# A change to a kernel

A Trainium2 kernel in raw Bass. Each change is traced through the code before it is run; then its result is given, and at the end why.

## The inputs

From the reference program:

~~~python
D_MODEL = 1024
BATCH = 1
SEQ = 256
DEPTH = 2
N_BRANCH = 4
BRANCH_WIDTH = 256
Q_BLOCK = 128
EPS = 1e-6
NEG_BIG = -1e30
DSA_HEADS = 4
DSA_HEAD_DIM = 64
DSA_Q_LATENT = 128
DSA_KV_LATENT = 128
IDX_HEADS = 8
IDX_DIM = 32
TOPK_MAX = 256
RWKV_HEADS = 4
RWKV_HEAD_DIM = 64
RWKV_LORA_W = 64
RWKV_LORA_A = 64
RWKV_LORA_G = 128
RWKV_GN_EPS = 64e-5
MLSTM_HEADS = 4
MLSTM_QK_DIM = 32
MLSTM_V_DIM = 64
MLSTM_CHUNK = 64
CONV_WIDTH = 4
GATE_SOFTCAP = 15.0
FOX_HEADS = 4
FOX_HEAD_DIM = 64
D_FF_DENSE = 2816
N_EXPERTS = 8
TOP_K_EXPERTS = 2
D_FF_EXPERT = 3584
N_DENSE_LAYERS = (DEPTH + 1) // 2
N_MOE_LAYERS = DEPTH // 2
DSA_SPLITS = (DSA_Q_LATENT, DSA_KV_LATENT, IDX_DIM, IDX_HEADS)
RWKV_WIDTH = RWKV_HEADS * RWKV_HEAD_DIM
RWKV_SPLITS = (RWKV_WIDTH, RWKV_WIDTH, RWKV_WIDTH, RWKV_LORA_W, RWKV_LORA_A, RWKV_LORA_G)
FOX_SPLITS = (FOX_HEADS * FOX_HEAD_DIM,) * 3 + (FOX_HEADS,)
GATE_SPLITS = (D_MODEL,) * N_BRANCH
D_IN = sum(GROUP_SPLITS)
~~~

The reference program's inputs, by name, type and shape:

~~~text
x: float32 [1, 256, 1024]
norm_mix_g: float32 [2, 1024]
w_in: float32 [2, 1024, 6964]
dsa_g_cq: float32 [2, 128]
dsa_g_ckv: float32 [2, 128]
dsa_g_kidx: float32 [2, 32]
dsa_w_uq: float32 [2, 128, 4, 128]
dsa_w_qidx: float32 [2, 128, 8, 32]
dsa_w_uv: float32 [2, 4, 128, 64]
rwkv_mu: float32 [2, 1024]
rwkv_w0: float32 [2, 256]
rwkv_w_up: float32 [2, 64, 256]
rwkv_a0: float32 [2, 256]
rwkv_a_up: float32 [2, 64, 256]
rwkv_g_up: float32 [2, 128, 256]
rwkv_k_k: float32 [2, 256]
rwkv_k_a: float32 [2, 256]
rwkv_r_k: float32 [2, 4, 64]
rwkv_ln_g: float32 [2, 256]
rwkv_ln_b: float32 [2, 256]
mlstm_conv_w: float32 [2, 4, 256]
mlstm_conv_b: float32 [2, 256]
mlstm_b_i: float32 [2, 4]
mlstm_b_f: float32 [2, 4]
mlstm_norm_g: float32 [2, 256]
fox_b_f: float32 [2, 4]
w_branch: float32 [2, 4, 256, 1024]
w_out: float32 [2, 1024, 1024]
norm_ffn_g: float32 [2, 1024]
ffn_w1: float32 [1, 1024, 2816]
ffn_w3: float32 [1, 1024, 2816]
ffn_w2: float32 [1, 2816, 1024]
moe_router: float32 [1, 1024, 8]
moe_w1: float32 [1, 8, 1024, 3584]
moe_w3: float32 [1, 8, 1024, 3584]
moe_w2: float32 [1, 8, 3584, 1024]
final_norm_g: float32 [1024]
~~~

## The kernel

This version passes the check below. Parts that the changes do not touch are left out, as marked.

~~~python
import numpy as np
# ... lines 2 to 7 stand in the diff
P = 128
D = 1024
T = 256
TT = T // P
KC = D // P
LAYERS = 2
FF_DENSE = 2816
FF_EXPERT = 3584
EXPERTS = 8
# ... lines 17 to 77 left out
        elif s in GROUPS or s.startswith("out"):
# ... lines 79 to 91 left out
RING = 6
PIECE = 2048
MIX_PIECES = sum(2 if (s in GROUPS or s.startswith("out")) else 1 if s.startswith("br") else 0 for s in SCHEDULE)
DENSE_BLOCKS = FF_DENSE // P
DENSE_GROUPS = -(-DENSE_BLOCKS // 4)
DENSE_PIECES = 4 * DENSE_GROUPS + DENSE_BLOCKS // 2
EXP_GROUPS = FF_EXPERT // 512
EXP_BLOCKS = FF_EXPERT // P
EXP_PIECES = 4 * EXP_GROUPS + EXP_BLOCKS // 2
FIRST_DENSE = MIX_PIECES
# ... lines 102 to 107 stand in the diff
        out[name] = (at, n)
        at += n
    return out, at
CONST, N_CONST = _columns([("ident", 128), ("pair_ones", 128), ("pair_mean", 128), ("negtri", 128), ("masks", 256),
                           ("level", 768), ("ident64", 64), ("reset", 256), ("ones", 256), ("before", 128),
                           ("iota", 256), ("pick", 8), ("eps", 1), ("gn_eps", 1), ("one", 1), ("is_f", 1), ("is_i", 1)])
SMALL, N_SMALL = _columns([("w_uq", 512), ("w_qidx", 256), ("w_uv", 256), ("wa_up", 256), ("g_up", 256), ("router", 64),
                           ("g_mix", 8), ("g_ffn", 8), ("mu", 8), ("w0", 2), ("a0", 2), ("k_k", 2), ("k_a", 2), ("r_k", 2),
                           ("ln_g", 2), ("ln_b", 2), ("conv_w", 8), ("conv_b", 2), ("gate_b", 1)])
ROW, N_ROW = _columns([("g_cq", 128), ("g_ckv", 128), ("g_kidx", 32), ("ml_g", 256)])
def constants():
    c = np.zeros((P, N_CONST), np.float32)
    i, j = np.arange(P)[:, None], np.arange(P)[None, :]
    def put(name, value):
        at, n = CONST[name]
# ... lines 123 to 145 left out
def build(nc, x_in, stream, small_in, row_in, const_in, final_in, out):
    sems = {}
    def sem(name):
        if name not in sems:
            sems[name] = nc.alloc_semaphore(name)
        return sems[name]
    def sb(name, shape):
        return nc.alloc_sbuf_tensor(name, shape, F32)
# ... lines 154 to 167 stand in the diff
        return const[:, at:at + n]
    def s_(l, name):
        at, n = SMALL[name]
        return small[l][:, at:at + n]
    def r_(l, name):
        at, n = ROW[name]
        return row[l][:, at:at + n]
    top = [0]
    def area(*shape):
        n = int(np.prod(shape))
        a = arena[:, top[0]:top[0] + n]
        top[0] += n
        assert top[0] <= ARENA, top[0]
        if len(shape) == 2:
            a = a.rearrange("p (a b) -> p a b", a=shape[0])
        if len(shape) == 3:
            a = a.rearrange("p (a b c) -> p a b c", a=shape[0], b=shape[1])
        if len(shape) == 4:
            a = a.rearrange("p (a b c d) -> p a b c d", a=shape[0], b=shape[1], c=shape[2])
        return a
# ... lines 188 to 218 left out
    top[0] = shared
# ... lines 220 to 235 left out
    Zm = area(8, T)
    bon = area(2, T)
    Ys, Yc, Yq = Wf, t0, cml
# ... lines 239 to 249 stand in the diff
    yexp = area(D)
    rank = area(TT, EXPERTS + 1)
    took = area(TT, EXPERTS + 1)
# ... lines 253 to 261 stand in the diff
        return pb[EP_BANK[name]][:, :].rearrange("p (a b) -> p a b", a=512 // n)
    def bank(name):
        return pb[EP_BANK[name]]
    def full(eng, l, name):
        b = EP_BANK[name]
        eng.wait_ge(sem(f"bank{b}_full"), l * len(EP_IN_BANK[b]) + EP_NO[name] + 1)
    def drained(eng, l, name):
        b = EP_BANK[name]
        eng.wait_ge(sem(f"bank{b}_free"), l * len(EP_IN_BANK[b]) + EP_NO[name] + 1)
    def freed(name):
        return sem(f"bank{EP_BANK[name]}_free")
    def begin(eng, l, name):
        b = EP_BANK[name]
        before = l * len(EP_IN_BANK[b]) + EP_NO[name]
# ... lines 276 to 279 left out
    HEADS = [(h, h // 2, slice(64 * (h % 2), 64 * (h % 2) + 64)) for h in range(4)]
    def tsl(tt):
        return slice(tt * P, tt * P + P)
    ctx_block = nc.Block()
# ... lines 284 to 307 stand in the diff
        sp.wait_ge(sem("out_ready"), 1)
        sp.dma_start(out.rearrange("b (t p) d -> p (b t) d", p=P), xn[:, :, :]).then_inc(sem("out_stored"), 16)
        sp.wait_ge(sem("out_stored"), 16)
    @block.tensor
    def _(pe):
        mm = nc.tensor.matmul
        pend = [0]
        ident = c_("ident")
        def smm(o, lhsT, rhs, start, stop):
            ins = mm(o, lhsT, rhs, start=start, stop=stop)
            if pend[0]:
                ins.then_inc(sem("piece_used"), pend[0])
                pend[0] = 0
            return ins
        def arrived(n):
            pe.wait_ge(sem(f"piece{n % RING}_in"), 16 * (n // RING + 1))
        def slot(n):
            return ring[:, n % RING, :].rearrange("p (k n) -> p k n", k=4)
        def slot2(n):
            return ring[:, n % RING, :].rearrange("p (k n) -> p k n", k=2)
        nxt = [0]
        def tm_group(outs, lhs, n0, at=0, width=512):
# ... lines 330 to 335 left out
                        ins.then_inc(sem("piece_used"), 1)
            return ins
        def fm_block(o, n0, at, width, last=False):
# ... lines 339 to 343 left out
                    ins.then_inc(sem("piece_used"), 1)
# ... lines 345 to 355 left out
        def z_group(l, step):
            n0 = nxt[0]
# ... lines 358 to 373 left out
                            ins.then_inc(sem("piece_used"), 1)
# ... lines 375 to 387 left out
                            ins.then_inc(sem("piece_used"), 1)
# ... lines 389 to 417 left out
        def out_group(l, half):
            n0 = nxt[0]
# ... lines 420 to 430 left out
                        ins.then_inc(sem("piece_used"), 1)
# ... lines 432 to 591 left out
        def rw_tr(l):
            def turn(ep, src):
# ... lines 594 to 657 left out
        def rw_state(l):
# ... lines 659 to 667 left out
            for c in range(2):
                cs = slice(64 * c, 64 * c + 64)
                begin(pe, l, f"rP{c}")
                for h, blk, ps in HEADS:
                    for tt in range(TT):
                        at = (blk * 2 + tt) * 64
# ... lines 674 to 676 left out
            for c in range(2):
                cs = slice(64 * c, 64 * c + 64)
                begin(pe, l, f"rG{c}")
                for h, blk, ps in HEADS:
                    for tt in range(TT):
                        at = (blk * 2 + tt) * 64
# ... lines 683 to 722 left out
        def mixer(l):
            nxt[0] = FIRST_MIX[l]
            for step in SCHEDULE:
# ... lines 726 to 782 left out
                elif step == "rw_state":
                    rw_state(l)
                elif step == "rw_Y":
# ... lines 786 to 824 stand in the diff
        dense()
        mixer(1)
        def route():
            drained(pe, 1, "norm_ffn1")
# ... lines 829 to 836 left out
            mm(pb[5][:, E1:2 * E1], c_("ones")[:, 0:P], took[:, 0, :], start=True, stop=False)
            mm(pb[5][:, E1:2 * E1], c_("before"), took[:, 1, :], start=False, stop=True)
            mm(pb[5][:, 2 * E1:3 * E1], c_("ones")[:, 0:P], took[:, 0, :], start=True, stop=False)
            mm(pb[5][:, 2 * E1:3 * E1], c_("ones")[:, 0:P], took[:, 1, :], start=False, stop=True).then_inc(sem("ranks"), 1)
        def gather(tag):
            for b in range(2):
# ... lines 843 to 874 stand in the diff
                    if g >= 1:
                        pe.wait_ge(sem(tag + "actT"), e * EXP_GROUPS + g)
                    for j in range(4):
                        ins = nc.tensor.transpose(pb[6][:, j * P:j * P + P], act[:, g % 2, j * P:j * P + P], ident)
                    ins.then_inc(sem(tag + "turned"), 1)
                def scatter(tt):
# ... lines 881 to 888 stand in the diff
                pe.wait_ge(sem(tag + "yexp"), e + 1)
                scatter(0)
                up(1)
                turn(0)
                scatter(1)
# ... lines 894 to 919 stand in the diff
                        pe.wait_ge(sem(tag + "added"), EXPERTS * 4 + half + 1)
                    mm(pb[4 + half][:, :], pickT[:, tsl(tt)], yexp[:, half * 512:half * 512 + 512], start=True, stop=True)\
                        .then_inc(sem(tag + "scattered"), 1)
        route()
        experts("main_", FIRST_EXPERT)
        pe.wait_ge(sem("over_known"), 1)
# ... lines 926 to 932 stand in the diff
        done = [0]
        def link(ins):
            done[0] += 1
            ins.then_inc(sem("act_chain"), 1)
            act_e.wait_ge(sem("act_chain"), done[0])
        def norm_stats(l, j):
# ... lines 939 to 943 left out
            a(stat[:, 2:4], stat[:, 0:2], ACT.Sqrt, bias=c_("eps"), scale=1.0 / D).then_inc(sem("norm_std"), 1)
        def evac_hT(l, step, gains):
            for b in range(2):
                full(act_e, l, f"{step}{b}")
                for kk in range(2):
                    k = 2 * b + kk
                    ins = a(hT[:, k, :], pb[b][:, kk * T:kk * T + T], ACT.Copy, scale=gains[:, k:k + 1] if gains is not None else 1.0)
                ins.then_inc(freed(f"{step}{b}"), 1)
# ... lines 952 to 962 left out
        def evac_probsT(l, eps):
            for i, ep in enumerate(eps):
                full(act_e, l, ep)
                a(probsT[:, 4 * i:4 * i + 4, :].rearrange("p a b -> p (a b)"), bank(ep)[:, :], ACT.Copy).then_inc(freed(ep), 1)
        def step_act(l, s):
            if s == "norm_mix":
                norm_stats(l, 2 * l)
# ... lines 970 to 976 stand in the diff
                full(act_e, l, s + "a")
                a(conv_in[:, :, 3:], bank2(s + "a"), ACT.Copy).then_inc(freed(s + "a"), 1)
            elif s == "z_lat":
                full(act_e, l, s + "a")
                a(z_lat[:, 0, :], bank(s + "a")[:, :], ACT.Copy).then_inc(freed(s + "a"), 1)
            elif s == "z_mvo":
                full(act_e, l, s + "a")
                a(z_mvo[:, 0, :], bank(s + "a")[:, :], ACT.Copy).then_inc(freed(s + "a"), 1)
            elif s == "z_fox":
                full(act_e, l, s + "a")
                a(foxq, bank2(s + "a"), ACT.Copy, scale=64 ** -0.5).then_inc(freed(s + "a"), 1)
            elif s == "z_rw0":
                full(act_e, l, s + "a")
                a(Zr[:, 0:2, 1:], bank2(s + "a"), ACT.Copy).then_inc(freed(s + "a"), 1)
            elif s == "z_rw1":
                full(act_e, l, s + "a")
                a(Zr[:, 4:6, 1:], bank2(s + "a"), ACT.Copy).then_inc(freed(s + "a"), 1)
            elif s[:4] == "gate":
                b, half = int(s[4]), int(s[5])
# ... lines 996 to 1038 left out
                a(g_tmp[0:96, :], g_exp[0:96, :], ACT.Ln, bias=const[0:96, CONST["one"][0]:CONST["one"][0] + 1]).then_inc(sem("gates_ln"), 1)
# ... lines 1040 to 1088 left out
            elif s == "rw_x0":
                for i in range(2):
                    full(act_e, l, f"rX0_{i}")
                    a(X[:, 4 * i:4 * i + 4, :].rearrange("p a b -> p (a b)"), bank(f"rX0_{i}")[:, :], ACT.Copy).then_inc(freed(f"rX0_{i}"), 1)
            elif s[:4] == "rw_m" and s[4:].isdigit():
                j = int(s[4])
                for i in range(2):
                    full(act_e, l, f"rZ{j}_{i}")
                    a(Z[:, 4 * i:4 * i + 4, :].rearrange("p a b -> p (a b)"), bank(f"rZ{j}_{i}")[:, :], ACT.Copy).then_inc(freed(f"rZ{j}_{i}"), 1)
            elif s == "rw_app":
                full(act_e, l, "rLkV")
                a(ALV[:, :, 64:128], bank("rLkV")[:, :].rearrange("p (q v) -> p q v", q=8), ACT.Copy).then_inc(freed("rLkV"), 1)
                for i in range(2):
                    full(act_e, l, f"rXA{i}")
                    a(XALV[:, 4 * i:4 * i + 4, :].rearrange("p a b -> p (a b)"), bank(f"rXA{i}")[:, :], ACT.Copy).then_inc(freed(f"rXA{i}"), 1)
            elif s == "rw_Y":
                full(act_e, l, "rY")
                a(Ys.rearrange("p a b -> p (a b)"), bank("rY")[:, :], ACT.Copy).then_inc(freed("rY"), 1)
            elif s == "rw_gn":
                act_e.wait_ge(sem("rw_yc"), l + 1)
# ... lines 1109 to 1114 stand in the diff
        act_e.wait_ge(sem("small_in"), 32 * LAYERS)
        act_e.wait_ge(sem("x_in"), 16)
        for l in range(LAYERS):
# ... lines 1118 to 1157 stand in the diff
        link(ins)
        a(stat[:, 2:4], stat[:, 0:2], ACT.Sqrt, bias=c_("eps"), scale=1.0 / D).then_inc(sem("norm_std"), 1)
    @block.vector
    def _(ve):
# ... lines 1162 to 1167 left out
        def tt_(o, i0, i1, op):
            return v.tensor_tensor(o, i0, i1, op)
        def ts(o, i0, s1, op0, s2=None, op1=ALU.bypass):
# ... lines 1171 to 1176 stand in the diff
            for tt in range(TT):
                ts(xn[:, tt, :], x[:, tt, :], stat[:, 4 + tt:5 + tt], ALU.mult).then_inc(sem("normed"), 1)
        def evac_hT(l, step, gains):
            for b in range(2, 4):
                full(ve, l, f"{step}{b}")
                for kk in range(2):
                    k = 2 * b + kk
                    if gains is None:
                        ins = v.tensor_copy(hT[:, k, :], pb[b][:, kk * T:kk * T + T])
                    else:
                        ins = ts(hT[:, k, :], pb[b][:, kk * T:kk * T + T], gains[:, k:k + 1], ALU.mult)
                ins.then_inc(freed(f"{step}{b}"), 1)
        def row_max(l, eps, max_sem, nmax):
            for i, ep in enumerate(eps):
                tt = i // 2
                full(ve, l, ep)
                first = 2 * (i % 2) if ep[0] == "d" else i % 2
                step = 1 if ep[0] == "d" else 2
                at = nmax + 4 * tt + first
                v.reduce_max(stat[:, at:at + step + 1:step], bank2(ep)[:, :, 0:P * (tt + 1)], AX.X, negate=True).then_inc(sem(max_sem), 1)
# ... lines 1197 to 1205 left out
        def step_vec(l, s):
            if s == "norm_mix":
                norm_rows(2 * l)
                evac_hT(l, s, s_(l, "g_mix"))
                v.memset(conv_in[:, :, 0:3], 0.0)
# ... lines 1211 to 1217 stand in the diff
                full(ve, l, s + "b")
                link(v.tensor_copy(z_idx, bank(s + "b")[:, T:T + 80].rearrange("p (a b) -> p a b", a=TT)))
                ts(g_pre[0:96, :], bank(s + "b")[0:96, 0:T], s_(l, "gate_b")[0:96, :], ALU.add).then_inc(freed(s + "b"), 1)
# ... lines 1221 to 1334 left out
            elif s == "ml_D":
                for i in range(3):
# ... lines 1337 to 1339 left out
                    at = 80 + 4 * tt + (0 if i == 0 else 2 * (i - 1))
# ... lines 1341 to 1436 left out
                v.tensor_copy(stat[:, 131:132], c_("one")).then_inc(sem("rw_alv"), 1)
# ... lines 1438 to 1444 left out
            elif s == "rw_state":
# ... lines 1446 to 1451 left out
                last = Wf.rearrange("p a (n c) -> p a n c", c=64)[:, :, :, 63]
# ... lines 1453 to 1471 left out
                v.tensor_copy(stat[:, 132:133], c_("one")).then_inc(sem("rw_yc"), 1)
# ... lines 1473 to 1480 left out
            elif s[:2] == "br":
                bi = int(s[2])
                for half in range(2):
                    for tt, ep in ((0, f"br{bi}{half}a"), (1, f"br{bi}{half}b")):
                        cols = slice(half * 512, half * 512 + 512)
# ... lines 1486 to 1500 left out
            elif s[:3] == "out":
                half = int(s[3])
                for tt, ep in ((0, s + "a"), (1, s + "b")):
                    cols = slice(half * 512, half * 512 + 512)
                    full(ve, l, ep)
                    tt_(x[:, tt, cols], x[:, tt, cols], bank(ep)[:, :], ALU.add).then_inc(freed(ep), 1)
                if half == 1:
                    drained(ve, l, "out1b")
                    v.tensor_copy(stat[:, 133:134], c_("one")).then_inc(sem("x_done"), 1)
        ve.wait_ge(sem("const_in"), 16)
        ve.wait_ge(sem("small_in"), 32 * LAYERS)
        ve.wait_ge(sem("x_in"), 16)
        for l in range(LAYERS):
# ... lines 1514 to 1522 stand in the diff
                        cols = slice(half * 512, half * 512 + 512)
                        ins = tt_(x[:, tt, cols], x[:, tt, cols], pb[4 + 2 * tt + half][:, :], ALU.add)
                ins.then_inc(sem("x_done"), 1)
        E1 = EXPERTS + 1
        v.memset(took[:, :, :], 0.0)
# ... lines 1528 to 1532 left out
        for tt in range(TT):
# ... lines 1534 to 1543 left out
        v.tensor_copy(stat[:, 134:135], c_("one")).then_inc(sem("top2_gap"), 1)
        for tt in range(TT):
# ... lines 1546 to 1553 left out
        for tt in range(TT):
            ins = tt_(rtmp[:, tt, 0:8], took[:, tt, 0:8], rtmp[:, tt, 56:64], ALU.subtract)
        link(ins)
        for tt in range(TT):
            ins = ts(weight[:, tt, 0:8], rtmp[:, tt, 0:8], rtmp[:, tt, 37:38], ALU.mult)
        link(ins)
        for tt in range(TT):
            ins = stt(weight[:, tt, 0:8], rtmp[:, tt, 56:64], rtmp[:, tt, 36:37], weight[:, tt, 0:8], ALU.mult, ALU.add)
        link(ins)
        ve.wait_ge(sem("ranks"), 1)
        link(v.tensor_copy(rank[:, :, :], pb[5][:, 0:2 * E1].rearrange("p (t e) -> p t e", t=TT)))
        link(v.tensor_reduce(over[:, 0:1], pb[5][:, 2 * E1:3 * E1], AX.X, ALU.max))
# ... lines 1566 to 1624 stand in the diff
        link(v.reciprocal(stat[:, 4:6], stat[:, 2:4]))
        ve.wait_ge(sem("final_in"), 16)
        for tt in range(TT):
            ins = stt(xn[:, tt, :], x[:, tt, :], stat[:, 4 + tt:5 + tt], final_g, ALU.mult, ALU.mult)
        ins.then_inc(sem("out_ready"), 1)
    @block.gpsimd
    def _(gp):
# ... lines 1632 to 1649 left out
def lay_out(inputs):
# ... lines 1651 to 1685 left out
    def put(l, name, value, rows_=slice(None)):
        at, width = SMALL[name]
# ... lines 1688 to 1698 left out
        for name, src in (("w0", "rwkv_w0"), ("a0", "rwkv_a0"), ("k_k", "rwkv_k_k"), ("k_a", "rwkv_k_a"),
                          ("r_k", "rwkv_r_k"), ("ln_g", "rwkv_ln_g"), ("ln_b", "rwkv_ln_b"), ("conv_b", "mlstm_conv_b")):
            put(l, name, f[src][l].reshape(2, P).T)
        put(l, "conv_w", f["mlstm_conv_w"][l].reshape(8, P).T)
        for at, src in ((0, "mlstm_b_i"), (32, "mlstm_b_f"), (64, "fox_b_f")):
# ... lines 1704 to 1718 left out
~~~

## The check

Each version is built for the chip and then run in the instruction-level simulator with its race detector on. The run must end, and the outputs must be finite and agree with the reference within bounds. A version can fail by a data race, a semaphore race, a deadlock, NaN or inf, wrong values, a read of memory that it has not written, or a refusal by the build. The simulator fills memory that was never written with NaN and refuses most reads of bytes that still belong to an earlier tile.

## Change 1, to the kernel above

~~~diff
--- before.py
+++ after.py
@@ -2,6 +2,7 @@
 import concourse.bass as bass
 import concourse.mybir as mybir
 F32 = mybir.dt.float32
+F32R = mybir.dt.float32r
 ALU = mybir.AluOpType
 ACT = mybir.ActivationFunctionType
 AX = mybir.AxisListType
@@ -102,6 +103,8 @@
 FIRST_MIX = [0, MIX_PIECES + DENSE_PIECES]
 FIRST_EXPERT = 2 * MIX_PIECES + DENSE_PIECES
 PIECES = FIRST_EXPERT + EXPERTS * EXP_PIECES
+SPLIT = 3
+SPLIT_RANGES = [(FIRST_DENSE, DENSE_PIECES), (FIRST_EXPERT, EXPERTS * EXP_PIECES)]
 def _columns(spec):
     at, out = 0, {}
     for name, n in spec:
@@ -154,14 +157,39 @@
     ring = sb("ring", [P, RING, PIECE])
     x = sb("resid", [P, TT, D])
     xn = sb("xn", [P, TT, D])
-    hT = sb("hT", [P, KC, T])
     const = sb("consts", [P, N_CONST])
     small = [sb(f"smalls{l}", [P, N_SMALL]) for l in range(LAYERS)]
     row = [sb(f"rows{l}", [P, N_ROW]) for l in range(LAYERS)]
     stat = sb("stat", [P, 256])
     over_i = nc.alloc_sbuf_tensor("over_i", [P, 1], mybir.dt.int32)
+    slab_at = -(-nc.sbuf_base // 32) * 32
+    SLAB = (nc.sbuf_top - slab_at) // 32 * 8
+    nc.alloc_sbuf_tensor("slab", [P, SLAB], F32)
+    placed = [0]
+    def place(name, shape, dtype):
+        n = int(np.prod(shape[1:]))
+        t = nc.alloc_sbuf_tensor_at(name, shape, dtype, offset=slab_at + 4 * placed[0])
+        placed[0] += n
+        assert placed[0] <= SLAB, (name, placed[0], SLAB)
+        return t
     ARENA = 27400
-    arena = sb("arena", [P, ARENA])
+    arena = place("arena", [P, ARENA], F32)
+    hT = place("hT", [P, KC, T], F32)
+    placed[0] = 0
+    w_h = place("w_h", [P, SPLIT, PIECE], F32R)
+    w_l = place("w_l", [P, SPLIT, PIECE], F32R)
+    phase = placed[0]
+    hT_h = place("hT_h", [P, KC, T], F32R)
+    hT_l = place("hT_l", [P, KC, T], F32R)
+    denseT_h = place("denseT_h", [P, DENSE_BLOCKS, T], F32R)
+    denseT_l = place("denseT_l", [P, DENSE_BLOCKS, T], F32R)
+    dsil = place("dsil", [P, 4, T], F32)
+    placed[0] = phase
+    actT_h = place("actT_h", [P, EXP_BLOCKS, P], F32R)
+    actT_l = place("actT_l", [P, EXP_BLOCKS, P], F32R)
+    hsel_h = place("hsel_h", [P, KC, P], F32R)
+    hsel_l = place("hsel_l", [P, KC, P], F32R)
+    experts_at = placed[0]
     pb = [nc.alloc_psum_tensor(f"bank{i}", [P, 512], F32) for i in range(8)]
     def c_(name):
         at, n = CONST[name]
@@ -239,11 +267,9 @@
     rwkv_top = top[0]
     top[0] = max(attn_top, rwkv_top)
     mtmp = area(512)
-    top[0] = 0
-    actT = area(EXP_BLOCKS, P)
+    top[0] = experts_at
     sil = area(2, 512)
     act = area(2, 512)
-    hsel = area(KC, P)
     pickT = area(T)
     pick = area(TT, P)
     pickg = area(TT, P)
@@ -253,9 +279,6 @@
     weight = area(TT, EXPERTS + 1)
     rtmp = area(TT, 64)
     over = area(8)
-    top[0] = 0
-    denseT = area(DENSE_BLOCKS, T)
-    dsil = area(4, T)
     assert top[0] < ARENA - D
     final_g = arena[:, ARENA - D:ARENA]
     def bank2(name, n=T):
@@ -284,24 +307,41 @@
     block = ctx_block.__enter__()
     @block.sync
     def _(sp):
+        def load(n, i=None):
+            step = 0 if i is None else i * RING
+            if n >= RING:
+                split_before = 0
+                is_split = False
+                for at, count in SPLIT_RANGES:
+                    if n - RING >= at + count:
+                        split_before += count
+                    elif n - RING >= at:
+                        split_before += n - RING - at
+                        is_split = True
+                if is_split:
+                    sp.wait_ge(sem("split_lo"), step + (split_before + 1))
+                else:
+                    sp.wait_ge(sem("piece_used"), step + (n - RING + 1))
+            src = stream[n] if i is None else stream[bass.ds(step + n, 1)].rearrange("a p n -> (a p) n")
+            sp.dma_start(ring[:, n % RING, :], src).then_inc(sem(f"piece{n % RING}_in"), 16)
         for n in range(RING):
-            sp.dma_start(ring[:, n, :], stream[n]).then_inc(sem(f"piece{n}_in"), 16)
-        whole = PIECES // RING
-        with sp.Fori(1, whole) as i:
-            for s in range(RING):
-                sp.wait_ge(sem("piece_used"), i * RING + (s + 1 - RING))
-                sp.dma_start(ring[:, s, :], stream[bass.ds(i * RING + s, 1)].rearrange("a p n -> (a p) n"))\
-                  .then_inc(sem(f"piece{s}_in"), 16)
-        for n in range(whole * RING, PIECES):
-            sp.wait_ge(sem("piece_used"), n + 1 - RING)
-            sp.dma_start(ring[:, n % RING, :], stream[n]).then_inc(sem(f"piece{n % RING}_in"), 16)
+            load(n)
+        edges = sorted({at + d + RING for at, count in SPLIT_RANGES for d in (0, count)} | {RING})
+        for lo, hi in zip(edges, edges[1:]):
+            hi = min(hi, PIECES)
+            rounds = (hi - lo) // RING
+            with sp.Fori(0, rounds) as i:
+                for s in range(RING):
+                    load(lo + s, i)
+            for n in range(lo + rounds * RING, hi):
+                load(n)
         sp.wait_ge(sem("over_known"), 1)
         more = sp.value_load(over_i[0:1, 0:1], min_val=0, max_val=1)
         with sp.If(more > 0):
             with sp.Fori(0, EXPERTS) as e:
                 for j in range(EXP_PIECES):
-                    n = FIRST_EXPERT + EXPERTS * EXP_PIECES + j
-                    sp.wait_ge(sem("piece_used"), e * EXP_PIECES + (n + 1 - RING))
+                    n = PIECES + j
+                    sp.wait_ge(sem("split_lo"), e * EXP_PIECES + (DENSE_PIECES + EXPERTS * EXP_PIECES + j + 1 - RING))
                     sp.dma_start(ring[:, n % RING, :],
                                  stream[bass.ds(e * EXP_PIECES + (FIRST_EXPERT + j), 1)].rearrange("a p n -> (a p) n"))\
                       .then_inc(sem(f"piece{n % RING}_in"), 16)
@@ -786,39 +826,48 @@
                     rw_Y(l)
                 elif step == "rw_gn":
                     rw_gn(l)
+        def parts(o, lhs, rhs, first, last):
+            (lh, ll), (rh, rl) = lhs, rhs
+            a = smm(o, lh, rh, first, False)
+            smm(o, lh, rl, False, False)
+            return a, smm(o, ll, rh, False, last)
+        def wparts(n, k, width, cols):
+            return tuple(w[:, n % SPLIT, :].rearrange("p (k n) -> p k n", n=width)[:, k, cols] for w in (w_h, w_l))
         def dense():
-            drained(pe, 0, "norm_ffn1")
             drained(pe, 0, "norm_ffn3")
             for g in range(DENSE_GROUPS):
-                n0 = FIRST_DENSE + 4 * g
+                base = 0 if g % 2 else 4
                 blocks = range(4 * g, min(4 * g + 4, DENSE_BLOCKS))
-                for b in blocks:
-                    if b >= 4:
-                        pe.wait_ge(sem("dense_act"), b - 3)
-                    for w in range(2):
+                for w in range(2):
+                    n0 = FIRST_DENSE + 4 * g + 2 * w
+                    for b in blocks:
+                        if w == 0 and b >= 8:
+                            pe.wait_ge(sem("dense_mul"), b - 7)
                         for k in range(KC):
-                            if k % 4 == 0:
-                                arrived(n0 + 2 * w + k // 4)
-                            ins = smm(pb[b % 4][:, w * T:w * T + T], slot(n0 + 2 * w + k // 4)[:, k % 4, (b % 4) * P:(b % 4) * P + P],
-                                      hT[:, k, :], k == 0, k == KC - 1)
-                            if b == blocks[-1] and w == 1 and k == 0:
-                                ins.then_inc(sem("piece_used"), 2)
-                            if b == blocks[-1] and w == 1 and k == 4:
-                                ins.then_inc(sem("piece_used"), 1)
-                    ins.then_inc(sem("dense_up"), 1)
-                pend[0] = 1
+                            if b == blocks[0] and k % 4 == 0:
+                                pe.wait_ge(sem("split_lo"), n0 - FIRST_DENSE + k // 4 + 1)
+                            c = (b - 4 * g) * P
+                            first, last = parts(pb[base + b % 4][:, w * T:w * T + T], wparts(n0 + k // 4, k % 4, 512, slice(c, c + P)),
+                                                (hT_h[:, k, :], hT_l[:, k, :]), k == 0, k == KC - 1)
+                            if b == blocks[-1] and k == 4:
+                                first.then_inc(sem("piece_used"), 1)
+                        if w == 1:
+                            last.then_inc(sem("dense_up"), 1)
+                    pend[0] = 1
             for c in range(DENSE_BLOCKS // 2):
                 n = FIRST_DENSE + 4 * DENSE_GROUPS + c
-                arrived(n)
+                pe.wait_ge(sem("split_lo"), 4 * DENSE_GROUPS + c + 1)
+                if c == 0:
+                    pe.wait_ge(sem("dense_mul"), 4 * (DENSE_GROUPS - 1))
                 pe.wait_ge(sem("dense_act"), 2 * c + 2)
                 for k in range(2):
                     b = 2 * c + k
                     for tt in range(TT):
                         for half in range(2):
-                            ins = smm(pb[4 + 2 * tt + half][:, :], denseT[:, b, tsl(tt)], slot2(n)[:, k, half * 512:half * 512 + 512],
-                                      b == 0, b == DENSE_BLOCKS - 1)
+                            _, last = parts(pb[4 + 2 * tt + half][:, :], (denseT_h[:, b, tsl(tt)], denseT_l[:, b, tsl(tt)]),
+                                            wparts(n, k, D, slice(half * 512, half * 512 + 512)), b == 0, b == DENSE_BLOCKS - 1)
                 pend[0] = 1
-            ins.then_inc(sem("dense_down"), 1)
+            last.then_inc(sem("dense_down"), 1)
         pe.wait_ge(sem("const_in"), 16)
         pe.wait_ge(sem("small_in"), 32 * LAYERS)
         mixer(0)
@@ -843,32 +892,35 @@
                 for j in range(4):
                     k = 4 * b + j
                     for tt in range(TT):
-                        ins = mm(pb[4 + b][:, j * P:j * P + P], xn[:, tt, k * P:k * P + P], pick[:, tt, :], start=tt == 0, stop=tt == 1)
+                        ins = mm(pb[2 + b][:, j * P:j * P + P], xn[:, tt, k * P:k * P + P], pick[:, tt, :], start=tt == 0, stop=tt == 1)
                 ins.then_inc(sem(tag + "gathered"), 1)
             for tt in range(TT):
                 ins = nc.tensor.transpose(pb[7][:, tsl(tt)], pickg[:, tt, :], ident)
             ins.then_inc(sem(tag + "gathered"), 1)
         def experts(tag, first):
+            split0 = DENSE_PIECES + first - FIRST_EXPERT
             pe.wait_ge(sem(tag + "ready"), 1)
             pe.wait_ge(sem(tag + "pick"), 1)
             gather(tag)
+            for half in range(2):
+                ins = mm(pb[4 + half][:, :], yexp[:, 0:P], yexp[:, 0:512], start=True, stop=True)
+            ins.then_inc(sem(tag + "down"), 1)
             with pe.Fori(0, EXPERTS) as e:
                 def up(g):
                     for w in range(2):
                         n0 = first + 4 * g + 2 * w
                         b = 2 * (g % 2) + w
-                        if w == 0:
-                            if g >= 2:
-                                pe.wait_ge(sem(tag + "act"), e * EXP_GROUPS + (g - 1))
+                        if w == 0 and g >= 2:
+                            pe.wait_ge(sem(tag + "act"), e * EXP_GROUPS + (g - 1))
                         for k in range(KC):
                             if k % 4 == 0:
-                                n = n0 + k // 4
-                                pe.wait_ge(sem(f"piece{n % RING}_in"), e * (16 * EXP_PIECES // RING) + 16 * (n // RING + 1))
-                            ins = smm(pb[b][:, :], hsel[:, k, :], slot(n0 + k // 4)[:, k % 4, :], k == 0, k == KC - 1)
+                                pe.wait_ge(sem("split_lo"), e * EXP_PIECES + (split0 + 4 * g + 2 * w + k // 4 + 1))
+                            a, last = parts(pb[b][:, :], (hsel_h[:, k, :], hsel_l[:, k, :]),
+                                            wparts(n0 + k // 4, k % 4, 512, slice(0, 512)), k == 0, k == KC - 1)
                             if k == 4:
-                                ins.then_inc(sem("piece_used"), 1)
+                                a.then_inc(sem("piece_used"), 1)
                         if w == 1:
-                            ins.then_inc(sem(tag + "up"), 1)
+                            last.then_inc(sem(tag + "up"), 1)
                         pend[0] = 1
                 def turn(g):
                     pe.wait_ge(sem(tag + "act"), e * EXP_GROUPS + (g + 1))
@@ -881,8 +933,8 @@
                     for half in range(2):
                         if tt == 1:
                             pe.wait_ge(sem(tag + "added"), e * 4 + (half + 1))
-                        ins = mm(pb[4 + half][:, :], pickT[:, tsl(tt)], yexp[:, half * 512:half * 512 + 512], start=True, stop=True)
-                        ins.then_inc(sem(tag + "scattered"), 1)
+                        mm(pb[4 + half][:, :], pickT[:, tsl(tt)], yexp[:, half * 512:half * 512 + 512], start=True, stop=True)\
+                            .then_inc(sem(tag + "scattered"), 1)
                 pend[0] = 1
                 pe.wait_ge(sem(tag + "hsel"), e + 1)
                 up(0)
@@ -894,26 +946,25 @@
                 for g in range(2, EXP_GROUPS):
                     up(g)
                     turn(g - 1)
+                pe.wait_ge(sem(tag + "pick"), e + 2)
+                pe.wait_ge(sem(tag + "pickT"), e + 1)
+                gather(tag)
                 turn(EXP_GROUPS - 1)
                 pe.wait_ge(sem(tag + "added"), e * 4 + 4)
                 for c in range(EXP_BLOCKS // 2):
                     n = first + 4 * EXP_GROUPS + c
-                    pe.wait_ge(sem(f"piece{n % RING}_in"), e * (16 * EXP_PIECES // RING) + 16 * (n // RING + 1))
+                    pe.wait_ge(sem("split_lo"), e * EXP_PIECES + (split0 + 4 * EXP_GROUPS + c + 1))
                     if c % 2 == 0:
                         pe.wait_ge(sem(tag + "actT"), e * EXP_GROUPS + (c // 2 + 1))
                     for k in range(2):
                         b = 2 * c + k
                         for half in range(2):
-                            ins = smm(pb[4 + half][:, :], actT[:, b, :], slot2(n)[:, k, half * 512:half * 512 + 512],
-                                      b == 0, b == EXP_BLOCKS - 1)
+                            _, last = parts(pb[4 + half][:, :], (actT_h[:, b, :], actT_l[:, b, :]),
+                                            wparts(n, k, D, slice(half * 512, half * 512 + 512)), b == 0, b == EXP_BLOCKS - 1)
                     pend[0] = 1
-                ins.then_inc(sem(tag + "down"), 1)
-                pe.wait_ge(sem(tag + "yexp"), e + 2)
-                pe.wait_ge(sem(tag + "pick"), e + 2)
-                pe.wait_ge(sem(tag + "pickT"), e + 1)
-                gather(tag)
+                last.then_inc(sem(tag + "down"), 1)
             pend[0] = 0
-            pe.wait_ge(sem(tag + "hsel"), EXPERTS + 1)
+            pe.wait_ge(sem(tag + "yexp"), EXPERTS + 1)
             for tt in range(TT):
                 for half in range(2):
                     if tt == 1:
@@ -926,7 +977,7 @@
         more = pe.value_load(over_i[0:1, 0:1], min_val=0, max_val=1)
         with pe.If(more > 0):
             pend[0] = 1
-            experts("over_", FIRST_EXPERT + EXPERTS * EXP_PIECES)
+            experts("over_", PIECES)
     @block.scalar
     def _(act_e):
         a = nc.scalar.activation
@@ -970,7 +1021,15 @@
                 evac_hT(l, s, s_(l, "g_mix"))
             elif s == "norm_ffn":
                 norm_stats(l, 2 * l + 1)
-                evac_hT(l, s, s_(l, "g_ffn"))
+                if l == 0:
+                    for b in range(4):
+                        full(act_e, l, f"{s}{b}")
+                        for kk in range(2):
+                            k = 2 * b + kk
+                            a(hT_h[:, k, :], pb[b][:, kk * T:kk * T + T], ACT.Copy, scale=s_(l, "g_ffn")[:, k:k + 1])\
+                                .then_inc(sem("hT_high"), 1)
+                else:
+                    evac_hT(l, s, s_(l, "g_ffn"))
             elif s == "mrg_tr":
                 evac_hT(l, s, None)
             elif s == "z_ml":
@@ -1109,6 +1168,11 @@
                 a(Yq, Yc, ACT.Square).then_inc(sem("rw_ysq"), 1)
                 full(act_e, l, "rVar")
                 a(lw.rearrange("p a b -> p (a b)"), bank("rVar")[:, :], ACT.Sqrt, bias=c_("gn_eps")).then_inc(freed("rVar"), 1)
+        def split_hi(count, n, e=None):
+            turn = 0 if e is None else e * (16 * EXP_PIECES // RING)
+            act_e.wait_ge(sem(f"piece{n % RING}_in"), turn + 16 * (n // RING + 1))
+            act_e.wait_ge(sem("piece_used"), (0 if e is None else e * EXP_PIECES) + (n - SPLIT + 1))
+            a(w_h[:, n % SPLIT, :], ring[:, n % RING, :], ACT.Copy).then_inc(sem("split_hi"), 1)
         hT_flat = [hT[:, 4 * tt:4 * tt + 4, :].rearrange("p a b -> p (a b)") for tt in range(TT)]
         kkn_std, kkn_max = cum, cml
         act_e.wait_ge(sem("const_in"), 16)
@@ -1118,40 +1182,69 @@
             for s in SCHEDULE:
                 step_act(l, s)
             if l == 0:
-                for b in range(DENSE_BLOCKS):
-                    act_e.wait_ge(sem("dense_up"), b + 1)
-                    if b >= 4:
-                        act_e.wait_ge(sem("dense_act"), b - 3)
-                    a(dsil[:, b % 4, :], pb[b % 4][:, 0:T], ACT.Silu).then_inc(sem("dense_silu"), 1)
+                def dense_silu(g):
+                    for b in range(4 * g, min(4 * g + 4, DENSE_BLOCKS)):
+                        act_e.wait_ge(sem("dense_up"), b + 1)
+                        if b >= 4:
+                            act_e.wait_ge(sem("dense_act"), b - 3)
+                        a(dsil[:, b % 4, :], pb[(0 if g % 2 else 4) + b % 4][:, 0:T], ACT.Silu).then_inc(sem("dense_silu"), 1)
+                def dense_high(g):
+                    for b in range(4 * g, min(4 * g + 4, DENSE_BLOCKS)):
+                        act_e.wait_ge(sem("dense_mul"), b + 1)
+                        a(denseT_h[:, b, :], dsil[:, b % 4, :], ACT.Copy).then_inc(sem("dense_high"), 1)
+                for n in range(DENSE_PIECES):
+                    split_hi(n, FIRST_DENSE + n)
+                    g = n // 4
+                    if 1 <= g <= DENSE_GROUPS and n % 4 == 0:
+                        dense_silu(g - 1)
+                    if 1 <= g <= DENSE_GROUPS and n % 4 == 1:
+                        dense_high(g - 1)
         act_e.wait_ge(sem("top2_gap"), 1)
         a(rtmp[:, :, 34:35], rtmp[:, :, 33:34], ACT.Exp).then_inc(sem("top2_exp"), 1)
-        def experts_act(tag):
+        def experts_act(tag, first):
             act_e.wait_ge(sem(tag + "ready"), 1)
             g_ffn = s_(1, "g_ffn")
-            def hsel_evac(count3):
+            def hsel_high(count):
                 for b in range(2):
-                    act_e.wait_ge(sem(tag + "gathered"), count3(b + 1))
+                    act_e.wait_ge(sem(tag + "gathered"), count(b + 1))
                     for j in range(4):
                         k = 4 * b + j
-                        ins = a(hsel[:, k, :], pb[4 + b][:, j * P:j * P + P], ACT.Copy, scale=g_ffn[:, k:k + 1])
-                ins.then_inc(sem(tag + "hsel"), 1)
-            hsel_evac(lambda n: n)
+                        a(hsel_h[:, k, :], pb[2 + b][:, j * P:j * P + P], ACT.Copy, scale=g_ffn[:, k:k + 1]).then_inc(sem(tag + "hsel_high"), 1)
+            hsel_high(lambda n: n)
             with act_e.Fori(0, EXPERTS) as e:
-                for g in range(EXP_GROUPS):
+                def hi(j):
+                    split_hi(None, first + j, e)
+                def silu(g):
                     act_e.wait_ge(sem(tag + "up"), e * EXP_GROUPS + (g + 1))
                     if g >= 2:
                         act_e.wait_ge(sem(tag + "act"), e * EXP_GROUPS + (g - 1))
                     a(sil[:, g % 2, :], pb[2 * (g % 2)][:, :], ACT.Silu).then_inc(sem(tag + "silu"), 1)
+                def actT_high(g):
+                    act_e.wait_ge(sem(tag + "turned"), e * EXP_GROUPS + (g + 1))
+                    a(actT_h[:, 4 * g:4 * g + 4, :].rearrange("p a b -> p (a b)"), pb[6][:, :], ACT.Copy).then_inc(sem(tag + "actT_high"), 1)
+                for g in range(EXP_GROUPS + 1):
+                    hi(4 * g)
+                    if g >= 1:
+                        silu(g - 1)
+                    if g >= 2:
+                        actT_high(g - 2)
+                    hi(4 * g + 1)
                     if g == 2:
                         act_e.wait_ge(sem(tag + "scattered"), e * 4 + 4)
                         act_e.wait_ge(sem(tag + "gathered"), e * 3 + 3)
                         a(pickT, pb[7][:, 0:T], ACT.Copy).then_inc(sem(tag + "pickT"), 1)
-                hsel_evac(lambda n: e * 3 + (3 + n))
-        experts_act("main_")
+                    if g < EXP_GROUPS:
+                        hi(4 * g + 2)
+                        hi(4 * g + 3)
+                hsel_high(lambda n: e * 3 + (3 + n))
+                actT_high(EXP_GROUPS - 1)
+                for j in range(4 * EXP_GROUPS + 2, EXP_PIECES):
+                    hi(j)
+        experts_act("main_", FIRST_EXPERT)
         act_e.wait_ge(sem("over_known"), 1)
         more = act_e.value_load(over_i[0:1, 0:1], min_val=0, max_val=1)
         with act_e.If(more > 0):
-            experts_act("over_")
+            experts_act("over_", PIECES)
         act_e.wait_ge(sem("x_done"), 2 * LAYERS)
         for tt in range(TT):
             ins = a(hT_flat[tt], x[:, tt, :], ACT.Square, accum_out=stat[:, tt:tt + 1])
@@ -1171,6 +1264,9 @@
             return v.tensor_scalar(o, i0, s1, s2, op0, op1)
         def stt(o, i0, s, i1, op0, op1, **k):
             return v.scalar_tensor_tensor(out=o, in0=i0, scalar=s, in1=i1, op0=op0, op1=op1, **k)
+        def split_lo(count, n, e=None):
+            ve.wait_ge(sem("split_hi"), (0 if e is None else e * EXP_PIECES) + (count + 1))
+            tt_(w_l[:, n % SPLIT, :], ring[:, n % RING, :], w_h[:, n % SPLIT, :].bitcast(F32), ALU.subtract).then_inc(sem("split_lo"), 1)
         def norm_rows(j):
             ve.wait_ge(sem("norm_std"), j + 1)
             link(v.reciprocal(stat[:, 4:6], stat[:, 2:4]))
@@ -1211,7 +1307,17 @@
                 v.memset(Zr[:, :, 0:1], 0.0)
             elif s == "norm_ffn":
                 norm_rows(2 * l + 1)
-                evac_hT(l, s, s_(l, "g_ffn"))
+                if l == 0:
+                    for b in range(4):
+                        for kk in range(2):
+                            k = 2 * b + kk
+                            if kk == 0:
+                                ve.wait_ge(sem("hT_high"), k + 2)
+                            ins = stt(hT_l[:, k, :], pb[b][:, kk * T:kk * T + T], s_(l, "g_ffn")[:, k:k + 1],
+                                      hT_h[:, k, :].bitcast(F32), ALU.mult, ALU.subtract)
+                        ins.then_inc(freed(f"{s}{b}"), 1)
+                else:
+                    evac_hT(l, s, s_(l, "g_ffn"))
             elif s == "mrg_tr":
                 evac_hT(l, s, None)
             elif s == "z_ml":
@@ -1514,9 +1620,22 @@
             for s in SCHEDULE:
                 step_vec(l, s)
             if l == 0:
-                for b in range(DENSE_BLOCKS):
-                    ve.wait_ge(sem("dense_silu"), b + 1)
-                    tt_(denseT[:, b, :], dsil[:, b % 4, :], pb[b % 4][:, T:2 * T], ALU.mult).then_inc(sem("dense_act"), 1)
+                def dense_mul(g):
+                    for b in range(4 * g, min(4 * g + 4, DENSE_BLOCKS)):
+                        ve.wait_ge(sem("dense_silu"), b + 1)
+                        tt_(dsil[:, b % 4, :], dsil[:, b % 4, :], pb[(0 if g % 2 else 4) + b % 4][:, T:2 * T], ALU.mult)\
+                            .then_inc(sem("dense_mul"), 1)
+                def dense_low(g):
+                    for b in range(4 * g, min(4 * g + 4, DENSE_BLOCKS)):
+                        ve.wait_ge(sem("dense_high"), b + 1)
+                        tt_(denseT_l[:, b, :], dsil[:, b % 4, :], denseT_h[:, b, :].bitcast(F32), ALU.subtract).then_inc(sem("dense_act"), 1)
+                for n in range(DENSE_PIECES):
+                    split_lo(n, FIRST_DENSE + n)
+                    g = n // 4
+                    if 1 <= g <= DENSE_GROUPS and n % 4 == 0:
+                        dense_mul(g - 1)
+                    if 1 <= g <= DENSE_GROUPS and n % 4 == 1:
+                        dense_low(g - 1)
                 ve.wait_ge(sem("dense_down"), 1)
                 for tt in range(TT):
                     for half in range(2):
@@ -1566,59 +1685,80 @@
         link(ts(over[:, 1:2], over[:, 0:1], float(P), ALU.is_gt))
         v.tensor_copy(over_i[:, 0:1], over[:, 1:2]).then_inc(sem("over_known"), 1)
         ve.wait_ge(sem("over_known"), 1)
-        def experts_vec(tag, first_slot, count0):
+        def experts_vec(tag, first_slot, first):
             iota = c_("iota")[:, first_slot:first_slot + P]
             def choose(e):
                 for tt in range(TT):
-                    r = rank[:, tt, e] if not isinstance(e, int) else rank[:, tt, e:e + 1]
-                    ts(pick[:, tt, :], iota, r, ALU.is_equal, took[:, tt, e] if not isinstance(e, int) else took[:, tt, e:e + 1], ALU.mult)
-                    ins = ts(pickg[:, tt, :], iota, r, ALU.is_equal,
-                             weight[:, tt, e] if not isinstance(e, int) else weight[:, tt, e:e + 1], ALU.mult)
+                    ts(pick[:, tt, :], iota, rank[:, tt, bass.ds(e, 1)], ALU.is_equal, took[:, tt, bass.ds(e, 1)], ALU.mult)
+                    ins = ts(pickg[:, tt, :], iota, rank[:, tt, bass.ds(e, 1)], ALU.is_equal, weight[:, tt, bass.ds(e, 1)], ALU.mult)
                 ins.then_inc(sem(tag + "pick"), 1)
             if tag == "main_":
                 v.memset(pickT[:, :], 0.0)
             v.memset(yexp[:, :], 0.0).then_inc(sem(tag + "ready"), 1)
             choose(0)
-            ve.wait_ge(sem(tag + "hsel"), 1)
-            v.tensor_copy(stat[:, 136:137], c_("one")).then_inc(sem(tag + "yexp"), 1)
+            g_ffn = s_(1, "g_ffn")
+            def hsel_low(count):
+                for k in range(KC):
+                    if k % 4 == 0:
+                        ve.wait_ge(sem(tag + "hsel_high"), count(k + 4))
+                    ins = stt(hsel_l[:, k, :], pb[2 + k // 4][:, (k % 4) * P:(k % 4) * P + P], g_ffn[:, k:k + 1],
+                              hsel_h[:, k, :].bitcast(F32), ALU.mult, ALU.subtract)
+                ins.then_inc(sem(tag + "hsel"), 1)
+            hsel_low(lambda k: k)
             with ve.Fori(0, EXPERTS) as e:
+                def lo(j):
+                    split_lo(DENSE_PIECES + first + j - FIRST_EXPERT, first + j, e)
+                def yexp_in():
+                    ve.wait_ge(sem(tag + "down"), e + 1)
+                    v.tensor_copy(yexp[:, 0:512], pb[4][:, :])
+                    v.tensor_copy(yexp[:, 512:1024], pb[5][:, :]).then_inc(sem(tag + "yexp"), 1)
                 def add(tt):
                     for half in range(2):
                         cols = slice(half * 512, half * 512 + 512)
                         ve.wait_ge(sem(tag + "scattered"), e * 4 + (2 * tt + half + 1))
                         tt_(x[:, tt, cols], x[:, tt, cols], pb[4 + half][:, :], ALU.add).then_inc(sem(tag + "added"), 1)
-                def turned(g):
-                    ve.wait_ge(sem(tag + "turned"), e * EXP_GROUPS + (g + 1))
-                    v.tensor_copy(actT[:, 4 * g:4 * g + 4, :].rearrange("p a b -> p (a b)"), pb[6][:, :]).then_inc(sem(tag + "actT"), 1)
-                for g in range(EXP_GROUPS):
+                def gate_up(g):
                     ve.wait_ge(sem(tag + "silu"), e * EXP_GROUPS + (g + 1))
                     tt_(act[:, g % 2, :], sil[:, g % 2, :], pb[2 * (g % 2) + 1][:, :], ALU.mult).then_inc(sem(tag + "act"), 1)
+                def actT_low(g):
+                    ve.wait_ge(sem(tag + "actT_high"), e * EXP_GROUPS + (g + 1))
+                    tt_(actT_l[:, 4 * g:4 * g + 4, :].rearrange("p a b -> p (a b)"), pb[6][:, :],
+                        actT_h[:, 4 * g:4 * g + 4, :].rearrange("p a b -> p (a b)").bitcast(F32), ALU.subtract).then_inc(sem(tag + "actT"), 1)
+                for g in range(EXP_GROUPS + 1):
+                    lo(4 * g)
+                    if g >= 1:
+                        gate_up(g - 1)
+                    if g >= 2:
+                        actT_low(g - 2)
+                    if g == 1:
+                        add(0)
+                    lo(4 * g + 1)
                     if g == 0:
-                        add(0)
-                    if g == 1:
-                        turned(0)
-                        add(1)
-                    if g >= 2:
-                        turned(g - 1)
-                turned(EXP_GROUPS - 1)
-                e1 = ve.snap(e + 1)
-                for tt in range(TT):
-                    ts(pick[:, tt, :], iota, rank[:, tt, bass.ds(e1, 1)], ALU.is_equal, took[:, tt, bass.ds(e1, 1)], ALU.mult)
-                    ins = ts(pickg[:, tt, :], iota, rank[:, tt, bass.ds(e1, 1)], ALU.is_equal, weight[:, tt, bass.ds(e1, 1)], ALU.mult)
-                ins.then_inc(sem(tag + "pick"), 1)
-                ve.wait_ge(sem(tag + "down"), e + 1)
-                v.tensor_copy(yexp[:, 0:512], pb[4][:, :])
-                v.tensor_copy(yexp[:, 512:1024], pb[5][:, :]).then_inc(sem(tag + "yexp"), 1)
+                        yexp_in()
+                    if g == 4:
+                        choose(ve.snap(e + 1))
+                    if g < EXP_GROUPS:
+                        lo(4 * g + 2)
+                        if g == 2:
+                            add(1)
+                        lo(4 * g + 3)
+                hsel_low(lambda k: e * KC + (KC + k))
+                actT_low(EXP_GROUPS - 1)
+                for j in range(4 * EXP_GROUPS + 2, EXP_PIECES):
+                    lo(j)
+            ve.wait_ge(sem(tag + "down"), EXPERTS + 1)
+            v.tensor_copy(yexp[:, 0:512], pb[4][:, :])
+            v.tensor_copy(yexp[:, 512:1024], pb[5][:, :]).then_inc(sem(tag + "yexp"), 1)
             for tt in range(TT):
                 for half in range(2):
                     cols = slice(half * 512, half * 512 + 512)
                     ve.wait_ge(sem(tag + "scattered"), EXPERTS * 4 + 2 * tt + half + 1)
                     tt_(x[:, tt, cols], x[:, tt, cols], pb[4 + half][:, :], ALU.add).then_inc(sem(tag + "added"), 1)
-        experts_vec("main_", 0, 0)
+        experts_vec("main_", 0, FIRST_EXPERT)
         more = ve.value_load(over_i[0:1, 0:1], min_val=0, max_val=1)
         with ve.If(more > 0):
             ve.wait_ge(sem("main_added"), 4 * EXPERTS + 4)
-            experts_vec("over_", P, 1)
+            experts_vec("over_", P, PIECES)
         ve.wait_ge(sem("main_added"), 4 * EXPERTS + 4)
         v.tensor_copy(stat[:, 137:138], c_("one")).then_inc(sem("x_done"), 1)
         ve.wait_ge(sem("norm_std"), 2 * LAYERS + 1)
~~~

### Trace

1. Hunks in order.
- `F32R`, `SPLIT = 3`, `SPLIT_RANGES` added.
- `hT` and `arena` move into `slab`; `w_h`, `w_l`, `hT_h/l`, `denseT_h/l`, `dsil`, `actT_h/l`, `hsel_h/l` alias it.
- Expert areas start at `experts_at`; old `denseT`, `dsil` areas go.
- SP: `load` waits on `split_lo` or `piece_used`.
- PE: `parts`, `wparts`; `dense` uses banks `base + b % 4`, drops `drained(pe, 0, "norm_ffn1")`.
- `gather` moves to banks 2, 3; priming matmuls into banks 4, 5 signal `down`.
- `scatter`: same form. `gather` moves before the last `turn`; tail waits on `yexp`.
- ACT: `hT_h`, `split_hi`, `dense_silu`, `dense_high`, `hsel_high`, `actT_high`.
- DVE: `split_lo`, `hT_l`, `dense_mul`, `dense_low`, `hsel_low`, `yexp_in`, `actT_low`, `choose` at g == 4.

2. Constants and layout. DENSE_BLOCKS 22, DENSE_GROUPS 6, DENSE_PIECES 35, EXP_GROUPS 7, EXP_PIECES 42 (divisible by 6 and 3). In words: `arena` 0-27399, `hT` 27400-29447. `w_h` 0-6143, `w_l` 6144-12287, `hT_h` 12288, `hT_l` 14336, `denseT_h` 16384, `denseT_l` 22016, `dsil` 27648-28671. Expert phase: `actT_h` 12288, `actT_l` 15872, `hsel_h` 19456, `hsel_l` 20480, `experts_at` 21504. Areas after it: 1024+1024+256+256+256+1024+54+128+8 = 4030, top 25534, under the assert bound 26376. `hT` grew nothing; it only moved, so the slab needs the old 29448 words.

3. Operands. ACT and DVE write `float32r` tiles in SBUF; the Trainium skill restricts that dtype as a destination only for DMA, and every DMA still lands in an fp32 tensor. Both matmul operands in `parts` are F32R. Each `tt_` and `stt` takes at most one PSUM tensor. The skill does not say more on F32R legality.

4. Do the first aliased writes overrun live mixer data? `hT_h` is written after `full(act_e, l, "norm_ffn{b}")`, which follows `norm_stats` and `x_done`. `split_hi(0)` follows those on ACT. `hT_l` waits on `hT_high`, so it is behind the same point. Layer 1 writes of `hT` (over `dsil`) come after `dense_down` and the `x` add. `hT_high` count: b = 0 waits 2, b = 3 waits 8, total 8. `drained norm_ffn3` is now raised by DVE after all four banks, so it covers the dropped `norm_ffn1` wait.

5. Ring and split slots. ACT overwrites `w_h[n % 3]` after `piece_used >= n - 2`, the release of piece n-3. DVE writes `w_l` after `split_hi >= count + 1`, behind that wait. SP refills after `split_lo`, which follows both reads of the slot. In `dense`, n0 is released at the last block's k == 4 and n0+1 through `pend`; 35 increments in order. `first` and `last` differ, so `dense_up` and `piece_used` sit on different matmuls. Edges are shifted by RING, so the kind of wait is constant inside each SP loop. Mixer 1's first load waits `split_lo` for piece n-6, and all 35 arrive.

6. Dense deadlock? `split_hi(4)` needs `piece_used` for piece 1, raised by the first matmul of g = 0, w = 1, which needs `split_lo >= 3`; available. Then `dense_silu(0)` needs pieces 2, 3 only. DVE: `split_lo(4)`, `dense_mul(0)`, `split_lo(5)`, `dense_low(0)`. `split_hi(5)` needs piece 2 released, at k == 4 of block 3. PE g = 1 needs `split_lo >= 6` at k = 4, given before `dense_low(0)`. No cycle. Last: g = 6 runs silu(5) at n = 24 and high(5) at n = 25; `split_hi(25)` needs piece 22 only.

7. Dense banks. g = 0 uses 4-7, g = 1 uses 0-3, g = 5 uses 0, 1. Block 8 reuses bank 4 after `dense_mul >= 1`, which follows silu(0). Down waits `dense_mul >= 20`, covering group 4 (blocks 16-19, banks 4-7). `dsil[b % 4]` is rewritten after `dense_act >= b - 3`. The earlier mixer users of banks 4-7 are left out. The printed lines close.

8. Expert prologue. `ready` follows `memset(yexp)`; the priming matmuls read zeros and raise `down` to 1. `yexp_in` at e = 0 copies banks 4, 5 into `yexp` after `down >= 1`, which also orders its write after the priming read. Bank 5 was read by DVE for `rank` and `over` before `over_known`, ahead of `ready`. `up(0)` waits `hsel >= 1`, so banks 2, 3 are free before `up(1)`. `pickT` memset precedes `yexp_in` on DVE.

9. Expert loop ordering, e = 0. PE: up(0), `yexp >= 1`, scatter(0), up(1), turn(0), scatter(1), up(2). DVE: lo(0), lo(1), yexp_in, lo(2), lo(3), lo(4), gate_up(0), add(0), lo(5), lo(6), lo(7), lo(8), gate_up(1), actT_low(0), lo(9), lo(10), add(1). hi(7) needs piece 4 released at k == 4 of up(1), needing lo(5); fine. hi(8) needs piece 5, released by the first matmul of up(1) w = 1. On ACT, g = 2: hi(8), silu(1), actT_high(0), hi(9), then `scattered >= 4`, which needs `added >= 2` from add(0); given. hi(9) needs piece 6, released in up(1). hi(10) needs piece 7, released by the first matmul of up(2), needing lo(8) and `act >= 1`. No cycle.

10. `choose(e + 1)` at g == 4 overwrites `pick`, `pickg`, read by the gather for e. lo(10) follows hi(10), which follows the `gathered >= 3e + 3` wait on ACT, so `split_hi` orders it. The gather writes bank 7 after `pickT >= e + 1`.

11. The moved gather writes banks 2, 3. Their last users are group 5: silu(5) reads bank 2, gate_up(5) reads bank 3. `turn(5)` waits `act >= 7e + 6` just before; closed. `hsel_h/l` are overwritten after `gathered`, raised on PE instructions after up(6); the Trainium skill ("TensorE: Matmul & The Clock Gate") states matmuls complete in program order. ACT g = 7: hi(28) needs piece 25, released inside up(6); hi(29) needs piece 26, k == 4 of up(6). Both precede the gather. `hsel_high`, then actT_high(6) after turn(6), which needs `actT >= 6` from actT_low(5) at g = 7. hi(30) needs piece 27, released by the first down matmul, needing lo(28) and `actT >= 1`. No cycle.

12. Banks 2, 3 and 6 shared by ACT and DVE. `hsel_low` waits `hsel_high >= 4` then 8 per bank (count(k + 4); in loop 8e + 12, 8e + 16, matching 8 from the prologue). actT_low waits for actT_high. Next turn(0) of e + 1 writes bank 6: down waited `actT >= 7e + 7` at c = 12. `actT_h` is rewritten after `turned`, behind the down matmuls on PE.

13. Banks 4, 5 and `yexp`. Down waits `added >= 4e + 4`. scatter(0) of e + 1 waits `yexp >= e + 2`, from `yexp_in` after `down >= e + 2`. `yexp_in` rewrites `yexp` after `down`, behind scatter(1). Trip boundary: hi(0) of e + 1 needs piece 39, released at c = 12; lo(1) needs hi(1), needing piece 40, released at c = 13; `down` follows. The loop-top `pend[0] = 1` at e = 0 supplies the count for the last mixer piece, so hi(0) needs two fewer, raised in left-out lines. The tail waits `down >= 9`, `yexp >= 9`: both total 9. `pickT` is rewritten after `scattered >= 4e + 4`. The `over_` branch needs more than 128 tokens on one expert; its counts use `PIECES` consistently.

14. Values. Three products hi·hi, hi·lo, lo·hi drop only lo·lo; start is on the first, stop on the last of each group, and w = 1's start in a shared bank follows the finished w = 0 group.

15. No printed line fails. The riskiest new access is `choose` at g == 4 over `pick`/`pickg`, closed by `act_e.wait_ge(sem(tag + "gathered"), e * 3 + 3)` through `split_hi`; F32R writes and the aliased allocations remain an unprinted risk. A pass is forecast.

Verdict before the run: it passes the check (chance of passing: 62 in 100).

### Result

The version passed the check.

## Why change 1 passed

A near version failed with a data race:

~~~text
PsumBankConflict: PSUM bank conflict (core 0): DVE READ(bank0) and the earlier Activation READ(bank0) both use PSUM bank 0, partitions 0-31, and nothing orders them: the earlier instruction is Activation instruction #126 and engine DVE is only synchronized with Activation instructions through #125.
Prior Instruction I-6397 : ACT Activation out=[dt.float32r@hT_h_53_set+256:[[2048, 128], [1, 256]]] in=[dt.float32@bank0_set+256:[[512, 128], [1, 256]], 0, dt.float32@smalls0_set+1609:[[1649, 128], [1, 1]], 0] func=ActivationFunctionType.Copy  update:S[hT_high]++1
[cut]
~~~

From that version to this one:

~~~diff
--- before.py
+++ after.py
@@ -1312,5 +1312,6 @@
                         for kk in range(2):
                             k = 2 * b + kk
-                            ve.wait_ge(sem("hT_high"), k + 1)
+                            if kk == 0:
+                                ve.wait_ge(sem("hT_high"), k + 2)
                             ins = stt(hT_l[:, k, :], pb[b][:, kk * T:kk * T + T], s_(l, "g_ffn")[:, k:k + 1],
                                       hT_h[:, k, :].bitcast(F32), ALU.mult, ALU.subtract)
@@ -1699,5 +1700,6 @@
             def hsel_low(count):
                 for k in range(KC):
-                    ve.wait_ge(sem(tag + "hsel_high"), count(k + 1))
+                    if k % 4 == 0:
+                        ve.wait_ge(sem(tag + "hsel_high"), count(k + 4))
                     ins = stt(hsel_l[:, k, :], pb[2 + k // 4][:, (k % 4) * P:(k % 4) * P + P], g_ffn[:, k:k + 1],
                               hsel_h[:, k, :].bitcast(F32), ALU.mult, ALU.subtract)
~~~

The weak place is the new pairing of ACT and DVE on one PSUM bank: ACT copies `pb[b]` into `hT_h`, then DVE reads the same bank to form `hT_l`. The rule comes from the Trainium skill ("PSUM — Partial Sum Buffer"), which holds that two engines may not touch one bank and quadrant at once, even for two reads at disjoint columns. The message reports two such unordered reads of bank 0. The earlier kernel avoided it for `hT` because `evac_hT` gave ACT banks 0, 1 and DVE banks 2, 3.

`hT_high` rises once per copy, two per bank. `if kk == 0: ve.wait_ge(sem("hT_high"), k + 2)` waits for 2, 4, 6, 8, so both ACT reads of a bank finish before DVE's first.

The near version waited `k + 1`. At k = 0 that is 1, met by the first copy alone, likely the message's #125. I-6397 (#126) reads `bank0_set+256` into `hT_h_53_set+256`, the k = 1 copy. The DVE read is not printed; it is likely the k = 0 `stt` on columns 0-255. The data dependence was met and the bank rule was not. The skill page says colliding readers on the chip mostly get wrong data.

`hsel_low` has the same shape on banks 2, 3, with four copies per bank and `count(k + 4)`. A failure there alone is not run.

The trace in hindsight. Steps 4 and 12 decided it. Step 12 checked the per-bank waits 4, 8, 8e + 12 and 8e + 16. Step 4 counted `hT_high` at 2 and 8 correctly but used it only for aliasing, without naming the bank rule for banks 0-3. Step 15 therefore ranked `choose` as riskiest, while the near run failed at the shared bank read. The pass settles the doubts on F32R writes and the aliased allocations for the build and simulator; the chip is not run. Steps 4, 5, 7 and 13 rested on left-out lines: `norm_stats`, the release of the last dense piece, the mixer's use of banks 4-7, and its `piece_used` count.

To carry over. When a change makes ScalarE and VectorE both read one PSUM bank, check that the second engine's wait count covers all of the first engine's reads of that bank, not just the slice whose result it consumes.
